# A change to a kernel

A Trainium2 kernel in Tile. Each change is traced through the code before it is run; then its result is given, and at the end why.

## The inputs

From the reference program:

~~~python
D_MODEL = 1024
BATCH = 1
SEQ = 512
DEPTH = 2
N_MIXERS = 2
N_A = (DEPTH + 1) // 2
N_B = DEPTH // 2
M_HEADS = 8
M_QK_DIM = 64
M_V_DIM = D_MODEL // M_HEADS
M_CHUNK = 64
M_F_BIAS_LO = 3.0
M_F_BIAS_HI = 6.0
M_IN_WIDTH = 2 * M_HEADS * M_QK_DIM + 2 * D_MODEL + 4 * M_HEADS
DILATED_GROUPS = ((128, 1), (512, 4), (2048, 16))
N_GROUPS = len(DILATED_GROUPS)
A_HEADS = 8
A_HEAD_DIM = D_MODEL // A_HEADS
A_IN_WIDTH = N_GROUPS * 3 * A_HEADS * A_HEAD_DIM
ROPE_DIM = A_HEAD_DIM // 4
ROPE_THETA = 500000.0
NEG_INF = -1e30
FFN_HIDDEN = -(-(8 * D_MODEL) // (3 * 256)) * 256
PLE_DIM = 256
EPS = 1e-6
kernel_name = "hybrid_mlstm_dilated_attn_encoder"
_first_inputs = setup_inputs
_narrow_inputs = setup_inputs
~~~

The reference program's inputs, by name, type and shape:

~~~text
x: float32 [1, 512, 1024]
p: float32 [2, 1, 512, 256]
positions: int32 [1, 512]
norm_mix: float32 [2, 1024]
a_w_in: float32 [1, 1024, 3104]
a_gate_bias: float32 [1, 32]
a_head_norm: float32 [1, 8, 128]
a_w_out: float32 [1, 1024, 1024]
b_w_in: float32 [1, 1024, 9216]
b_w_out: float32 [1, 1024, 1024]
norm_ffn: float32 [2, 1024]
w_gate: float32 [2, 1024, 2816]
w_up: float32 [2, 1024, 2816]
w_down: float32 [2, 2816, 1024]
norm_ple: float32 [2, 1024]
ple_gate: float32 [2, 1024, 1024]
ple_proj: float32 [2, 256, 1024]
final_norm: float32 [1024]
~~~

## The kernel

This version passes the check below.

~~~python
import math
from contextlib import ExitStack
import numpy as np
import concourse.bass as bass
import concourse.tile as tile
from concourse import mybir
from concourse._compat import with_exitstack
from concourse.masks import make_identity
F32 = mybir.dt.float32
F32R = mybir.dt.float32r
I32 = mybir.dt.int32
AF = mybir.ActivationFunctionType
ALU = mybir.AluOpType
AX = mybir.AxisListType
PSUM = bass.MemoryType.PSUM
DRAM = bass.MemoryType.DRAM
S, D, P = 512, 1024, 128
KT = D // P
NH = 8
FF = 2816
JT = FF // P
EPS = 1e-6
NEG = -1e30
WST = 3
@with_exitstack
def encoder_kernel(
    ctx: ExitStack,
    tc: tile.TileContext,
    x: bass.AP,
    p: bass.AP,
    positions: bass.AP,
    norm_mix: bass.AP,
    a_w_in: bass.AP,
    a_gate_bias: bass.AP,
    a_head_norm: bass.AP,
    a_w_out: bass.AP,
    b_w_in: bass.AP,
    b_w_out: bass.AP,
    norm_ffn: bass.AP,
    w_gate: bass.AP,
    w_up: bass.AP,
    w_down: bass.AP,
    norm_ple: bass.AP,
    ple_gate: bass.AP,
    ple_proj: bass.AP,
    final_norm: bass.AP,
    out: bass.AP,
    stop: str = "",
    dbg=None,
):
    nc = tc.nc
    V, A, G, T = nc.vector, nc.scalar, nc.gpsimd, nc.tensor
    cst = ctx.enter_context(tc.tile_pool(name="cst", bufs=1))
    up = ctx.enter_context(tc.tile_pool(name="up", bufs=1))
    wp = ctx.enter_context(tc.tile_pool(name="wp", bufs=1))
    sm = ctx.enter_context(tc.tile_pool(name="sm", bufs=1))
    pp = ctx.enter_context(tc.tile_pool(name="pp", bufs=1, space=PSUM))
    dr = ctx.enter_context(tc.tile_pool(name="dr", bufs=1, space=DRAM))
    cnt = [0]
    def nm(s):
        cnt[0] += 1
        return f"{s}_{cnt[0]}"
    def ut(shape=(P, S), dt=F32, tag="u", bufs=62):
        return up.tile(list(shape), dt, tag=tag, name=nm(tag), bufs=bufs)
    def small(shape, tag, bufs=2, dt=F32):
        return sm.tile(list(shape), dt, tag=tag, name=nm(tag), bufs=bufs)
    def ps(tag="pj", shape=(P, S), bufs=3):
        return pp.tile(list(shape), F32, tag=tag, name=nm(tag), bufs=bufs)
    def f(t):
        return t.bitcast(F32)
    def a_tile(t, i):
        return t[:, i * P:(i + 1) * P]
    def b_tile(t, r):
        return t[:, r::4]
    def tok_b(t):
        return t.rearrange("p (u r) -> p r u", r=4)
    def b_ord(t):
        return t.rearrange("p (r u) -> p r u", r=4)
    def wload(src, r0, nk, c0, ncol=256):
        stg = wp.tile([P, KT, 256], F32, tag="wst", name=nm("wst"), bufs=WST)
        nc.sync.dma_start(
            stg[:, :nk, :ncol],
            src[r0:r0 + nk * P, c0:c0 + ncol].rearrange("(k p) c -> p k c", p=P))
        return stg
    def wsplit(src, shape, eng=V):
        hi = wp.tile(list(shape), F32R, tag="wh", name=nm("wh"), bufs=3)
        lo = wp.tile(list(shape), F32R, tag="wl", name=nm("wl"), bufs=3)
        A.copy(hi, src)
        eng.tensor_tensor(lo, src, f(hi), op=ALU.subtract)
        return hi, lo
    def wcols(stg, nk, c, eng=V):
        return wsplit(stg[:, :nk, c * P:(c + 1) * P], (P, nk, P), eng)
    def mm3(o, ah, al, bh, bl, start, stop_):
        T.matmul(o, ah, bh, start=start, stop=False)
        T.matmul(o, ah, bl, start=False, stop=False)
        T.matmul(o, al, bh, start=False, stop=stop_)
    ident = cst.tile([P, P], F32, name="ident")
    make_identity(nc, ident)
    ones = cst.tile([P, 1], F32, name="ones")
    V.memset(ones, 1.0)
    warm = small((P, 1), "warm", 1)
    A.copy(warm, ones)
    hT = [cst.tile([P, S], F32, name=f"hT{k}") for k in range(KT)]
    NW_MIX, NW_FFN, NW_PLE, NW_HEAD = 0, 16, 32, 48
    nrow, nrow2 = ut((16, P)), ut((40, P))
    nw = cst.tile([P, 56], F32, name="nw")
    def norm_cols(rows, c0):
        t = ps("s", (P, rows.shape[0]), 3)
        T.transpose(t, rows, ident[:rows.shape[0], :rows.shape[0]])
        V.tensor_copy(nw[:, c0:c0 + rows.shape[0]], t)
    xt = [[None] * 2 for _ in range(4)]
    for hf in range(2):
        for i in range(4):
            if 4 * hf + i == 2:
                nc.sync.dma_start(nrow, norm_mix.rearrange("l (k p) -> (l k) p", p=P))
            t = ut()
            nc.sync.dma_start(t, x[0, i * P:(i + 1) * P, hf * 512:(hf + 1) * 512])
            xt[i][hf] = t
    for idx, src in enumerate((norm_ffn, norm_ple)):
        nc.sync.dma_start(nrow2[16 * idx:16 * idx + 16, :], src.rearrange("l (k p) -> (l k) p", p=P))
    nc.sync.dma_start(nrow2[32:40, :], a_head_norm.rearrange("l k p -> (l k) p"))
    norm_cols(nrow, 0)
    class Norm:
        def __init__(self, wcol):
            self.wcol = wcol
            self.xh, self.xl = [], []
            self.q = None
            self.rcol = None
        def add(self, k, square=True):
            h = hT[k]
            w = nw[:, self.wcol + k:self.wcol + k + 1]
            hi, lo = ut(dt=F32R), ut(dt=F32R)
            A.activation(hi, h, AF.Copy, scale=w)
            V.scalar_tensor_tensor(lo, h, w, f(hi), op0=ALU.mult, op1=ALU.subtract)
            self.xh.append(hi)
            self.xl.append(lo)
            if square:
                self.square(k)
        def square(self, k):
            s = ut()
            A.activation(s, hT[k], AF.Square)
            if self.q is None:
                self.q = s
            else:
                (G if k < KT - 1 else V).tensor_tensor(self.q, self.q, s, op=ALU.add)
        def stats(self, btiles=False):
            sp = ps("s", (P, 8), 3)
            for i in range(4):
                T.matmul(sp[:, i:i + 1], a_tile(self.q, i), ones, start=True, stop=True)
                if btiles:
                    T.matmul(sp[:, 4 + i:5 + i], b_tile(self.q, i), ones, start=True, stop=True)
            self.rcol = rsqrt_cols(sp[:, :8 if btiles else 4], 8 if btiles else 4, 1.0 / D)
        def bcast(self, by_pe=False):
            if by_pe:
                bp = ps("s", (P, S), 3)
                for i in range(4):
                    T.matmul(bp[:, i * P:(i + 1) * P], self.rcol[:, i:i + 1].to_broadcast([P, P]), ident,
                             start=True, stop=True)
                self.rB = ut()
                V.tensor_copy(self.rB, bp)
                return
            d = dr.tile([S], F32, tag="rbd", name=nm("rbd"), bufs=2)
            nc.sync.dma_start(d.rearrange("(i p) -> p i", p=P), self.rcol[:, 0:4])
            self.rB = ut()
            nc.sync.dma_start(self.rB, d.partition_broadcast(P))
        def ra(self, i):
            return self.rcol[:, i:i + 1]
        def rb(self, r):
            return self.rcol[:, 4 + r:5 + r]
    nhalf = cst.tile([P, 8], F32, name="nhalf")
    G.memset(nhalf, -0.5)
    def rsqrt_cols(src, n, scale):
        ms = small((P, n), f"ms{n}")
        V.tensor_scalar(ms, src, scale, EPS, op0=ALU.mult, op1=ALU.add)
        r = small((P, n), f"rs{n}")
        t = small((P, n), f"rt{n}")
        G.tensor_tensor(r, ms, nhalf[:, :n], op=ALU.pow)
        G.tensor_tensor(t, r, r, op=ALU.mult)
        G.tensor_tensor(t, t, ms, op=ALU.mult)
        G.tensor_scalar(t, t, -0.5, 1.5, op0=ALU.mult, op1=ALU.add)
        G.tensor_tensor(r, r, t, op=ALU.mult)
        return r
    ssx = small((P, 2, 4), "ssx", 1)
    for hf in range(2):
        for i in range(4):
            t = ut()
            A.activation(t, xt[i][hf], AF.Square, accum_out=ssx[:, hf, i:i + 1])
    def done(tiles):
        for k, t in enumerate(tiles):
            nc.sync.dma_start(dbg[k * P:(k + 1) * P, :], t)
    NROW = 40
    keep = ut((NROW, S))
    G.memset(keep, 1.0)
    G.memset(keep[0:8].rearrange("p (i t) -> p i t", i=4)[:, :, 0:1], 0.0)
    G.memset(keep[32:40].rearrange("p (i t) -> p i t", i=4)[:, :, 127:128], 0.0)
    m = ut((NROW, S))
    c = ut((NROW, S))
    G.memset(m, 0.0)
    G.memset(c, 0.0)
    gs = cst.tile([NROW, 3, 4], F32, name="gs")
    G.memset(gs, 0.0)
    bm = ut()
    G.memset(bm, 0.0)
    n = Norm(NW_MIX)
    for k in range(KT):
        tp = ps("s", (P, S), 3)
        for r in range(4):
            T.transpose(tp[:, r * P:(r + 1) * P],
                        xt[r][k // 4][:, (k % 4) * P:(k % 4 + 1) * P], ident)
        V.tensor_copy(hT[k], tp)
        n.add(k, False)
        if k == 3:
            V.tensor_tensor(ssx[:, 0], ssx[:, 0], ssx[:, 1], op=ALU.add)
            n.rcol = rsqrt_cols(ssx[:, 0], 4, 1.0 / D)
    a_in = a_w_in[0]
    gsm = small((P, KT, 4, 8), "gsm", 1)
    nc.scalar.dma_start(gsm.rearrange("p k b c -> p k (b c)"),
                        a_in[:, 3072:3104].rearrange("(k p) c -> p k c", p=P))
    gst = wp.tile([P, KT, 256], F32, tag="wst", name="gst", bufs=WST)
    G.memset(gst[:, :, :P], 0.0)
    G.tensor_copy(gst[:, :, :P].rearrange("p k (b c) -> p k b c", b=4)[:, :, :, 0:8], gsm)
    gbias = cst.tile([NROW, 2], F32, name="gbias")
    G.memset(gbias, 0.0)
    for e in range(4):
        g0 = 32 * (e % 2)
        nc.scalar.dma_start(gbias[g0:g0 + 8, e // 2:e // 2 + 1],
                            a_gate_bias[:, 8 * e:8 * e + 8].rearrange("a e -> e a"))
    gh, gl = wcols(gst, KT, 0)
    gp = ps()
    for k in range(KT):
        mm3(gp, gh[:, k], gl[:, k], n.xh[k], n.xl[k], k == 0, k == KT - 1)
    n.bcast(by_pe=True)
    ig = ut((NROW, S))
    zf = ut((NROW, S))
    V.tensor_tensor(ig, gp[0:NROW], n.rB[0:NROW], op=ALU.mult)
    V.tensor_tensor(zf, gp[64:64 + NROW], n.rB[64:64 + NROW], op=ALU.mult)
    V.tensor_scalar(ig, ig, gbias[:, 0:1], None, op0=ALU.add)
    lf = ut((NROW, S))
    A.activation(lf, zf, AF.Abs, bias=gbias[:, 1:2])
    A.activation(lf, lf, AF.Exp, scale=-1.0)
    A.activation(lf, lf, AF.Ln, bias=1.0)
    V.tensor_scalar(zf, zf, gbias[:, 1:2], 0.0, op0=ALU.add, op1=ALU.min)
    V.tensor_tensor(lf, zf, lf, op=ALU.subtract)
    V.tensor_tensor_scan(c[0:8], keep[0:8], lf[0:8], 0.0, ALU.mult, ALU.add)
    V.tensor_tensor_scan(c[32:40, ::-1], keep[32:40, ::-1], lf[32:40, ::-1], 0.0, ALU.mult, ALU.add)
    V.tensor_tensor_scan(m[0:8], lf[0:8], ig[0:8], 0.0, ALU.add, ALU.max)
    V.tensor_tensor_scan(m[32:40, ::-1], lf[32:40, ::-1], ig[32:40, ::-1], 0.0, ALU.add, ALU.max)
    arow = ut((NROW, S))
    V.tensor_tensor(arow, c, m, op=ALU.subtract)
    ad = dr.tile([16, S], F32, name="ad")
    nc.sync.dma_start(ad[0:8], arow[0:8])
    nc.sync.dma_start(ad[8:16], arow[32:40])
    V.tensor_tensor(bm[0:NROW], ig, c, op=ALU.subtract)
    A.activation(bm[64:64 + NROW], m, AF.Exp, scale=-1.0)
    c4 = c.rearrange("p (i t) -> p i t", i=4)
    V.tensor_copy(gs[0:8, 0, :], c4[0:8, :, 127])
    V.tensor_copy(gs[32:40, 0, :], c4[32:40, :, 0])
    V.tensor_tensor(gs[0:8, 1, 0:3], gs[0:8, 0, 0:3], gs[0:8, 0, 1:4], op=ALU.add)
    V.tensor_tensor(gs[0:8, 2, 0:2], gs[0:8, 1, 0:2], gs[0:8, 0, 2:4], op=ALU.add)
    V.tensor_tensor(gs[32:40, 1, 1:4], gs[32:40, 0, 1:4], gs[32:40, 0, 0:3], op=ALU.add)
    V.tensor_tensor(gs[32:40, 2, 2:4], gs[32:40, 1, 2:4], gs[32:40, 0, 0:2], op=ALU.add)
    gx = ut((NROW, 12, NROW))
    V.tensor_tensor(gx, ident[:NROW, :NROW].unsqueeze(1).to_broadcast([NROW, 12, NROW]),
                    gs.rearrange("p d i -> p (d i)").unsqueeze(2).to_broadcast([NROW, 12, NROW]), op=ALU.mult)
    bcol = cst.tile([P, 5, 4, NROW], F32, name="bcol")
    amask = cst.tile([P, 2, P], F32, name="amask")
    G.memset(amask, 0.0)
    for d, sg in ((0, 1), (1, -1)):
        G.affine_select(out=amask[:, d, :], in_=amask[:, d, :], pattern=[[sg, P]], compare_op=ALU.is_ge,
                        fill=NEG, base=0, channel_multiplier=-sg)
    def rowload(src, c0, eng=V):
        stg = wload(src, 0, KT, c0)
        return [wsplit(stg[:, 4 * e:4 * e + 4, :], (P, 4, 256), eng) for e in range(2)]
    def rowproj(src, c0, xsl, evict, halves=None):
        halves = halves or rowload(src, c0)
        for i in range(4):
            o = ps("pj", (P, 256), 3)
            for k in range(KT):
                wh, wl = halves[k // 4]
                mm3(o, xsl(n.xh[k], i), xsl(n.xl[k], i), wh[:, k % 4], wl[:, k % 4], k == 0, k == KT - 1)
            evict(o, i)
    def pair_proj(pr):
        stg = wp.tile([P, KT, 256], F32, tag="wst", name=nm("wst"), bufs=WST)
        for e in range(2):
            nc.sync.dma_start(stg[:, :, e * P:(e + 1) * P],
                              a_in[:, 512 * e + P * pr:512 * e + P * pr + P].rearrange("(k p) c -> p k c", p=P))
        qk = []
        for e in range(2):
            wh, wl = wcols(stg, KT, e, V if pr else G)
            o = ps()
            for k in range(KT):
                mm3(o, wh[:, k], wl[:, k], n.xh[k], n.xl[k], k == 0, k == KT - 1)
            t = ut()
            V.tensor_tensor(t, o, n.rB, op=ALU.mult)
            for hh in range(2):
                own, oth = (slice(64 * g, 64 * g + 64) for g in (hh, 1 - hh))
                if e == 0:
                    hi, lo = ut(dt=F32R), ut(dt=F32R)
                    A.activation(hi[own], t[own], AF.Copy, scale=0.125)
                    A.activation(hi[oth], t[own], AF.Copy, scale=0.125)
                    V.scalar_tensor_tensor(lo[own], t[own], 0.125, f(hi[own]), op0=ALU.mult, op1=ALU.subtract)
                    V.scalar_tensor_tensor(lo[oth], t[own], 0.125, f(hi[own]), op0=ALU.mult, op1=ALU.subtract)
                    qk.append((hi, lo))
                else:
                    st = ut(dt=F32R)
                    A.copy(st[own], t[own])
                    V.tensor_tensor(st[oth], t[own], f(st[own]), op=ALU.subtract)
                    qk.append(st)
        vt = [ut((P, 2, P + 1)) for _ in range(4)]
        for i in range(4):
            G.memset(vt[i][:, :, P:P + 1], 1.0)
        rowproj(a_in, D + 256 * pr, a_tile, lambda o, i: A.activation(
            vt[i][:, :, 0:P], o.rearrange("p (h d) -> p h d", h=2), AF.Copy, scale=n.ra(i)),
            rowload(a_in, D + 256 * pr, V if pr else G))
        return qk, vt
    def gate_proj(pr):
        og = [ut((P, 2, 256)) for _ in range(2)]
        def o_evict(o, i):
            t = og[i // 2][:, i % 2]
            A.activation(t, o, AF.Sigmoid, scale=n.ra(i))
        rowproj(a_in, 2 * D + 256 * pr, a_tile, o_evict)
        return og
    late = {}
    def bcast_rows(h):
        rows = []
        for d in range(2):
            ab = ut()
            nc.sync.dma_start(ab, ad[8 * d + h].partition_broadcast(P))
            rows.append(ab.rearrange("p (i q) -> p i q", i=4))
        return rows
    mh, ml = [], []
    def mlstm_pair(pr, qk, vt):
        hs = [ut() for _ in range(2)]
        ssq = small((P, 2, 4), "ssq", 4)
        def weigh(hh):
            h = 2 * pr + hh
            rows = bcast_rows(h)
            (qh, ql), k = qk[hh], qk[2 + hh]
            pt = [[None] * 4, [None] * 4]
            for s in range(4):
                sp = ps("s", (P, S), 3)
                T.matmul(sp, k[:, s * P:(s + 1) * P], qh, start=True, stop=False)
                T.matmul(sp, k[:, s * P:(s + 1) * P], ql, start=False, stop=True)
                for d in range(2):
                    w = ut()
                    w4 = w.rearrange("p (i q) -> p i q", i=4)
                    e = 32 * d + h
                    late["pool"] = G.tensor_tensor(w4[:, s], rows[d][:, s], amask[:, d, :], op=ALU.add)
                    n_ = 3 - s if d == 0 else s
                    if n_:
                        js = slice(s + 1, 4) if d == 0 else slice(0, s)
                        g = bcol[:, 1:1 + n_, s, e] if d == 0 else bcol[:, n_:0:-1, s, e]
                        G.tensor_tensor(w4[:, js], rows[d][:, js], g.unsqueeze(2).to_broadcast([P, n_, P]), op=ALU.add)
                    lo, hi = (s * P, S) if d == 0 else (0, (s + 1) * P)
                    A.activation(w[:, lo:hi], w[:, lo:hi], AF.Exp, bias=bcol[:, 0, s, e:e + 1])
                    V.tensor_tensor(w[:, lo:hi], w[:, lo:hi], sp[:, lo:hi], op=ALU.mult)
                    pt[d][s] = w
            return pt
        def values_of(hh, pt):
            h = 2 * pr + hh
            for j in range(4):
                o = ps("o", (P, 2, P + 1), 2)
                for d in range(2):
                    ks = list(range(0, j + 1)) if d == 0 else list(range(j, 4))
                    for s in ks:
                        T.matmul(o[:, d, :], pt[d][s][:, j * P:(j + 1) * P], vt[s][:, hh, :],
                                 start=s == ks[0], stop=s == ks[-1])
                den = small((P, 2), "den", 4)
                V.scalar_tensor_tensor(den, o[:, :, P], -1.0, bcol[:, 4, j, h::32], op0=ALU.mult, op1=ALU.max)
                V.tensor_tensor(den, o[:, :, P], den, op=ALU.max)
                V.reciprocal(den, den)
                dst = hs[hh][:, j * P:(j + 1) * P]
                A.activation(dst, o[:, 0, 0:P], AF.Copy, scale=den[:, 0:1])
                V.scalar_tensor_tensor(dst, o[:, 1, 0:P], den[:, 1:2], dst, op0=ALU.mult, op1=ALU.add)
                sq = small((P, P), "sq", 2)
                A.activation(sq, dst, AF.Square, accum_out=ssq[:, hh, j:j + 1])
        pts = [weigh(0), weigh(1)]
        for hh in range(2):
            values_of(hh, pts[hh])
        return hs, ssq
    def finish_pair(pr, hs, ssq, og):
        rn = rsqrt_cols(ssq.rearrange("p h i -> p (h i)"), 8, 1.0 / P)
        for hh in range(2):
            h = 2 * pr + hh
            tp = ps("s", (P, S), 3)
            for j in range(4):
                dst = hs[hh][:, j * P:(j + 1) * P]
                V.scalar_tensor_tensor(dst, dst, rn[:, 4 * hh + j:4 * hh + j + 1],
                                       og[j // 2][:, j % 2, hh * P:hh * P + P], op0=ALU.mult, op1=ALU.mult)
                T.transpose(a_tile(tp, j), dst, ident)
            w = nw[:, NW_HEAD + h:NW_HEAD + h + 1]
            hi, lo = ut(dt=F32R), ut(dt=F32R)
            A.activation(hi, tp, AF.Copy, scale=w)
            V.scalar_tensor_tensor(lo, tp, w, f(hi), op0=ALU.mult, op1=ALU.subtract)
            mh.append(hi)
            ml.append(lo)
    first = pair_proj(0)
    norm_cols(nrow2, 16)
    bp = ps("s", (P, 4, P), 3)
    for i in range(4):
        T.transpose(bp[:, i, :], bm[:, i * P:(i + 1) * P], ident)
    A.copy(bcol[:, 0], bp[:, :, 0:NROW])
    A.copy(bcol[:, 4], bp[:, :, 64:64 + NROW])
    gb = ps("s", (P, 3, 4 * NROW), 3)
    T.matmul(gb.rearrange("p d e -> p (d e)"), ones[:NROW].to_broadcast([NROW, P]),
             gx.rearrange("p a b -> p (a b)"), start=True, stop=True)
    V.tensor_copy(bcol[:, 1:4].rearrange("p d i e -> p (d i e)"), gb.rearrange("p d e -> p (d e)"))
    cells = [mlstm_pair(pr, *(pair_proj(pr) if pr else first)) for pr in range(4)]
    ogs = [gate_proj(0)]
    for pr in range(4):
        if pr < 3:
            ogs.append(gate_proj(pr + 1))
        finish_pair(pr, *cells[pr], ogs[pr])
    def colproj(src, xh, xl, nk, evict, ncols):
        for c2 in range(ncols // 256):
            o = [ps(), ps()]
            for k0 in range(0, nk, KT):
                kn = min(KT, nk - k0)
                st = wload(src, k0 * P, kn, 256 * c2)
                for cc in range(2):
                    wh, wl = wcols(st, kn, cc)
                    for k in range(kn):
                        mm3(o[cc], wh[:, k], wl[:, k], xh[k0 + k], xl[k0 + k],
                            k0 + k == 0, k0 + k == nk - 1)
                    if k0 + kn == nk:
                        evict(o[cc], 2 * c2 + cc)
    def residual(nxt):
        def ev(o, k):
            V.tensor_tensor(hT[k], o, hT[k], op=ALU.add)
            nxt.add(k)
        return ev
    nf = Norm(NW_FFN)
    colproj(a_w_out[0], mh, ml, KT, residual(nf), D)
    if stop == "mix0":
        return done(hT)
    nf.stats()
    nf.bcast()
    def ffn(l, n, nxt, rows=True):
        ah, al = [], []
        for j2 in range(JT // 2):
            sg = wload(w_gate[l], 0, KT, 256 * j2)
            su = wload(w_up[l], 0, KT, 256 * j2)
            for cc in range(2):
                og_ = ps()
                wh, wl = wcols(sg, KT, cc)
                for k in range(KT):
                    mm3(og_, wh[:, k], wl[:, k], n.xh[k], n.xl[k], k == 0, k == KT - 1)
                gt = ut()
                V.tensor_tensor(gt, og_, n.rB, op=ALU.mult)
                A.activation(gt, gt, AF.Silu)
                ou = ps("o", (P, S), 2)
                wh, wl = wcols(su, KT, cc)
                for k in range(KT):
                    mm3(ou, wh[:, k], wl[:, k], n.xh[k], n.xl[k], k == 0, k == KT - 1)
                u = ut()
                V.tensor_tensor(u, ou, n.rB, op=ALU.mult)
                V.tensor_tensor(u, u, gt, op=ALU.mult)
                hi, lo = ut(dt=F32R), ut(dt=F32R)
                A.copy(hi, u)
                V.tensor_tensor(lo, u, f(hi), op=ALU.subtract)
                ah.append(hi)
                al.append(lo)
        pt = ple_in(l)
        colproj(w_down[l], ah, al, JT, residual(nxt), D)
        if rows:
            nxt.stats()
            nxt.bcast()
        return pt
    def ple_in(l):
        rows = []
        for r in range(4):
            t = ut((P, 256))
            nc.sync.dma_start(t, p[l, 0, r * P:(r + 1) * P, :])
            rows.append(t)
        ph, pl = [], []
        for k in range(2):
            tp = ps("s", (P, S), 3)
            for r in range(4):
                T.transpose(tp[:, r * P:(r + 1) * P], rows[r][:, k * P:(k + 1) * P], ident)
            hi, lo = ut(dt=F32R), ut(dt=F32R)
            A.copy(hi, tp)
            V.tensor_tensor(lo, tp, f(hi), op=ALU.subtract)
            ph.append(hi)
            pl.append(lo)
        return ph, pl
    def ple(l, n, nxt, pt):
        ph, pl = pt
        pend = {}
        def ev(o, k):
            t = ut()
            V.tensor_tensor(t, o, n.rB, op=ALU.mult)
            A.activation(t, t, AF.Sigmoid)
            c2, cc = k // 2, k % 2
            if cc == 0:
                pend["w"] = wload(ple_proj[l], 0, 2, 256 * c2)
            wh, wl = wcols(pend["w"], 2, cc)
            o2 = ps("s", (P, S), 3)
            for kk in range(2):
                mm3(o2, wh[:, kk], wl[:, kk], ph[kk], pl[kk], kk == 0, kk == 1)
            V.tensor_tensor(t, t, o2, op=ALU.mult)
            V.tensor_tensor(hT[k], t, hT[k], op=ALU.add)
            nxt.add(k)
        colproj(ple_gate[l], n.xh, n.xl, KT, ev, D)
        nxt.stats(btiles=True)
        nxt.bcast()
    with tc.issue_after(late["pool"].ins):
        ROPE = 32
        inv = (500000.0 ** (-np.arange(0, ROPE, 2, dtype=np.float64) / ROPE)).astype(np.float32)
        frow = small((1, 32), "frow", 1)
        for e in range(16):
            G.memset(frow[:, e::16], float(inv[e]))
        fps = ps("s", (32, 1), 3)
        T.matmul(fps, frow, ones[0:1, :], start=True, stop=True)
        fcol = small((32, 1), "fcol", 1)
        V.tensor_copy(fcol, fps)
        pi = ut((32, S), I32)
        nc.gpsimd.dma_start(pi, positions[0].partition_broadcast(32))
        ang = ut((32, S))
        V.tensor_copy(ang, pi)
        V.tensor_scalar(ang, ang, fcol, None, op0=ALU.mult)
        MAGIC = 1.5 * 2.0 ** 23
        C1 = 6.28125
        C2 = float(np.float32(np.round((2 * math.pi - C1) * 2 ** 21) / 2 ** 21))
        C3 = float(np.float32(2 * math.pi - C1 - C2))
        sgn = cst.tile([32, 1], F32, name="sgn")
        G.memset(sgn, 1.0)
        G.memset(sgn[0:16], -1.0)
        def trig(t, shift):
            kq = ut((32, S))
            V.tensor_scalar(kq, ang, 1.0 / (2 * math.pi), shift / (2 * math.pi), op0=ALU.mult, op1=ALU.add)
            V.tensor_scalar(kq, kq, MAGIC, None, op0=ALU.add)
            V.tensor_scalar(kq, kq, -MAGIC, None, op0=ALU.add)
            V.scalar_tensor_tensor(t, kq, -C1, ang, op0=ALU.mult, op1=ALU.add)
            V.scalar_tensor_tensor(t, kq, -C2, t, op0=ALU.mult, op1=ALU.add)
            V.scalar_tensor_tensor(t, kq, -C3, t, op0=ALU.mult, op1=ALU.add)
            if shift:
                V.tensor_scalar(t, t, shift, None, op0=ALU.add)
            lim = 3.1415925
            V.tensor_scalar(t, t, lim, -lim, op0=ALU.min, op1=ALU.max)
            A.activation(t, t, AF.Sin)
        RS = cst.tile([32, S], F32, name="RS")
        RC = cst.tile([P, S], F32, name="RC")
        trig(RS, 0.0)
        trig(RC[0:32], math.pi / 2)
        gA = cst.tile([P, 3, 2, P], F32, name="gA")
        G.memset(gA, 0.0)
        for e in range(3):
            blk = gA[:, e, 0]
            G.affine_select(out=blk, in_=blk, pattern=[[1, P]], compare_op=ALU.is_ge,
                            fill=NEG, base=64, channel_multiplier=-1)
            G.affine_select(out=blk, in_=blk, pattern=[[-1, P]], compare_op=ALU.is_ge,
                            fill=NEG, base=64, channel_multiplier=1)
            lf_, rt_ = gA[:, e, 1, 64:P], gA[:, e, 1, 0:64]
            if e == 0:
                G.memset(lf_, NEG)
            else:
                G.affine_select(out=lf_, in_=lf_, pattern=[[1, 64]], compare_op=ALU.is_ge,
                                fill=NEG, base=0, channel_multiplier=-1)
            if e == 2:
                G.memset(rt_, NEG)
            else:
                G.affine_select(out=rt_, in_=rt_, pattern=[[-1, 64]], compare_op=ALU.is_ge,
                                fill=NEG, base=64 - P, channel_multiplier=1)
        gB = cst.tile([P, 2, P], F32, name="gB")
        G.tensor_copy(gB[:, 0], gA[:, 0, 0])
        cls = small((4, P), "cls", 1)
        G.memset(cls, 1.0)
        G.affine_select(out=cls, in_=cls, pattern=[[0, 32], [1, 4]], compare_op=ALU.is_equal,
                        fill=0.0, base=0, channel_multiplier=-1)
        cps = ps("s", (P, P), 3)
        T.matmul(cps, cls, cls, start=True, stop=True)
        V.tensor_scalar(gB[:, 1], cps, -NEG, NEG, op0=ALU.mult, op1=ALU.add)
    def swap(src, nq, to_b):
        d = dr.tile([S, nq], F32, tag=f"swd{nq}", name=nm("swd"), bufs=3)
        va = d.rearrange("(i p) q -> p i q", p=P)
        vb = d.rearrange("(u r) q -> u r q", r=4)
        o = small((P, 4, nq), f"swo{nq}", 3)
        nc.sync.dma_start(va if to_b else vb, src)
        nc.sync.dma_start(o, vb if to_b else va)
        return o
    npl = Norm(NW_PLE)
    pt = ffn(0, nf, npl)
    if stop == "ffn0":
        return done(hT)
    n1 = Norm(NW_MIX + 8)
    ple(0, npl, n1, pt)
    if stop == "ple0":
        return done(hT)
    n = n1
    rB = n.rB
    V.scalar_tensor_tensor(RS, RS, sgn, rB[0:32], op0=ALU.mult, op1=ALU.mult)
    V.tensor_tensor(RC[0:32], RC[0:32], rB[0:32], op=ALU.mult)
    A.copy(RC[32:64], rB[32:64])
    A.copy(RC[64:P], rB[64:P])
    b_in = b_w_in[0]
    SC = P ** -0.5
    def col(g, s, h):
        return ((g * 3 + s) * NH + h) * P
    def rope_evict(o, dst, b_layout):
        view = tok_b if b_layout else (lambda t: t)
        V.tensor_tensor(dst, view(o), view(RC), op=ALU.mult)
        sh = ut((32, S))
        V.stream_shuffle(sh, o[0:32], [(e + 16) % 32 for e in range(32)])
        G.tensor_tensor(sh, sh, RS, op=ALU.mult)
        G.tensor_tensor(dst[0:32], dst[0:32], view(sh), op=ALU.add)
    def values(pr):
        vs = []
        for g in range(3):
            t = [ut((P, 2, 256)) for _ in range(2)]
            scl = n.ra if g == 0 else n.rb
            rowproj(b_in, col(g, 2, 2 * pr), a_tile if g == 0 else b_tile, lambda o, i: A.activation(
                t[i // 2][:, i % 2], o, AF.Copy, scale=scl(i)))
            vs.append([t[i // 2][:, i % 2] for i in range(4)])
        t = [ut((P, 2, 256)) for _ in range(2)]
        side = [t[i // 2][:, i % 2] for i in range(4)]
        for i in range(4):
            if i < 3:
                G.tensor_copy(side[i][0:64], vs[0][i + 1][0:64])
            else:
                G.memset(side[i][0:64], 0.0)
            if i > 0:
                G.tensor_copy(side[i][64:P], vs[0][i - 1][64:P])
            else:
                G.memset(side[i][64:P], 0.0)
        vs.append(side)
        return vs
    def qk_head(h):
        res = {}
        for g in range(3):
            for s in range(2):
                c0 = col(g, s, h)
                stg = wp.tile([P, KT, 256], F32, tag="wst", name=nm("wst"), bufs=WST)
                nc.sync.dma_start(stg[:, :, :P], b_in[:, c0:c0 + P].rearrange("(k p) c -> p k c", p=P))
                wh, wl = wcols(stg, KT, 0)
                o = ps("o", (P, S), 2) if h == 0 and g + s == 1 else ps()
                for k in range(KT):
                    mm3(o, wh[:, k], wl[:, k], n.xh[k], n.xl[k], k == 0, k == KT - 1)
                if g == 0 and s == 1:
                    t = ut()
                    rope_evict(o, t, False)
                    t4 = t.rearrange("p (i t) -> p i t", i=4)
                    kh, kl = ([ut((P, 2, 256), F32R) for _ in range(2)] for _ in range(2))
                    for b, i0, ni, c0, w, i1, c1 in ((0, 0, 2, 0, P, 0, 0), (1, 0, 2, 0, P, 2, 0),
                                                     (0, 0, 2, P, 64, 1, 0), (1, 0, 1, P, 64, 3, 0),
                                                     (0, 1, 1, 192, 64, 0, 64), (1, 0, 2, 192, 64, 1, 64)):
                        d = (slice(None), slice(i0, i0 + ni), slice(c0, c0 + w))
                        z = t4[:, i1:i1 + ni, c1:c1 + w]
                        A.copy(kh[b][d], z)
                        G.tensor_tensor(kl[b][d], z, f(kh[b][d]), op=ALU.subtract)
                    for kk in (kh, kl):
                        G.memset(f(kk[1])[:, 1, P:192], 0.0)
                        G.memset(f(kk[0])[:, 0, 192:256], 0.0)
                    t = (kh, kl)
                elif g == 0:
                    t = ut()
                    rope_evict(o, t, False)
                    hi, lo = ut(dt=F32R), ut(dt=F32R)
                    A.copy(hi, t)
                    V.tensor_tensor(lo, t, f(hi), op=ALU.subtract)
                    t = (hi, lo)
                else:
                    t = ut()
                    rope_evict(o, b_ord(t), True)
                res[g, s] = t
        return res
    def scores(qk):
        pA = [ut((P, 2, 256)) for _ in range(2)]
        pB = [ut((P, 2, 256)) for _ in range(2)]
        mx = small((P, 2, 4), "mx", 2)
        st = small((P, 4, 2), "st", 2)
        dB = small((P, 4), "dB", 2)
        ng = small((P, 2, 4), "ng", 2)
        (qh, ql), (kh, kl) = qk[0, 0], qk[0, 1]
        for i in range(4):
            o = ps("s", (P, 256), 3)
            mm3(o, a_tile(qh, i), a_tile(ql, i), kh[i // 2][:, i % 2], kl[i // 2][:, i % 2], True, True)
            e = 0 if i == 0 else (2 if i == 3 else 1)
            V.tensor_tensor_reduce(pA[i // 2][:, i % 2], o, gA[:, e].rearrange("p s t -> p (s t)"),
                                   1.0, -3e38, ALU.add, ALU.max, mx[:, 0, i:i + 1])
        for r in range(4):
            o = ps("s", (P, 256), 3)
            for g in (1, 2):
                T.matmul(o[:, (g - 1) * P:g * P], qk[g, 0][:, r * P:(r + 1) * P],
                         qk[g, 1][:, r * P:(r + 1) * P], start=True, stop=True)
            V.tensor_tensor_reduce(pB[r // 2][:, r % 2], o, gB.rearrange("p s q -> p (s q)"),
                                   1.0, -3e38, ALU.add, ALU.max, mx[:, 1, r:r + 1])
        V.tensor_scalar(ng, mx, -SC, None, op0=ALU.mult)
        V.tensor_copy(st[:, :, 0], ng[:, 0])
        for i in range(4):
            A.activation(pA[i // 2][:, i % 2], pA[i // 2][:, i % 2], AF.Exp, bias=ng[:, 0, i:i + 1],
                         scale=SC, accum_out=st[:, i, 1:2])
            A.activation(pB[i // 2][:, i % 2], pB[i // 2][:, i % 2], AF.Exp, bias=ng[:, 1, i:i + 1],
                         scale=SC, accum_out=dB[:, i:i + 1])
        so = swap(st, 2, True)
        e2 = small((P, 2, 4), "e2", 2)
        mn = small((P, 4), "mn", 2)
        V.tensor_tensor(mn, so[:, :, 0], ng[:, 1], op=ALU.min)
        V.tensor_tensor(e2[:, 0], so[:, :, 0], mn, op=ALU.subtract)
        V.tensor_tensor(e2[:, 1], ng[:, 1], mn, op=ALU.subtract)
        A.activation(e2, e2, AF.Exp, scale=-1.0)
        dn = small((P, 2, 4), "dn", 2)
        V.tensor_tensor(dn[:, 0], e2[:, 0], so[:, :, 1], op=ALU.mult)
        V.tensor_tensor(dn[:, 1], e2[:, 1], dB, op=ALU.mult)
        V.tensor_tensor(dn[:, 0], dn[:, 0], dn[:, 1], op=ALU.add)
        V.reciprocal(dn[:, 0], dn[:, 0])
        V.tensor_tensor(e2, e2, dn[:, 0:1].to_broadcast([P, 2, 4]), op=ALU.mult)
        sa = swap(e2[:, 0].unsqueeze(2), 1, False)
        aA = sa[:, :, 0]
        for b in range(2):
            V.tensor_tensor(pA[b], pA[b], aA[:, 2 * b:2 * b + 2].unsqueeze(2).to_broadcast([P, 2, 256]),
                            op=ALU.mult)
            V.tensor_tensor(pB[b], pB[b], e2[:, 1, 2 * b:2 * b + 2].unsqueeze(2).to_broadcast([P, 2, 256]),
                            op=ALU.mult)
        return pA, pB
    def attend(pr, probs, vs):
        o = [ps("o", (P, S), 2) for _ in range(2)]
        def turned(e, bi):
            src, sel = probs[e][bi // 2], bi % 2
            tp = ps("s", (P, S), 3)
            for i in range(4):
                T.transpose(tp[:, i * P:(i + 1) * P], src[i // 2][:, i % 2, sel * P:(sel + 1) * P], ident)
            pt = ut()
            if bi % 2:
                V.tensor_copy(pt, tp)
            else:
                A.copy(pt, tp)
            return pt
        def product(e, bi, pt):
            vv = vs[(0, 3, 1, 2)[bi]]
            for i in range(4):
                T.matmul(a_tile(o[e], i) if bi < 2 else b_tile(o[e], i), vv[i][:, e * P:(e + 1) * P],
                         pt[:, i * P:(i + 1) * P], start=bi == 0 and i == 0, stop=bi == 3 and i == 3,
                         skip_group_check=True)
        todo = []
        for bi in range(4):
            for e in range(2):
                todo.append((e, bi, turned(e, bi)))
                if len(todo) > 3:
                    product(*todo.pop(0))
        for t in todo:
            product(*t)
        for e in range(2):
            hi, lo = ut(dt=F32R), ut(dt=F32R)
            A.copy(hi, o[e])
            V.tensor_tensor(lo, o[e], f(hi), op=ALU.subtract)
            mh.append(hi)
            ml.append(lo)
    mh, ml = [], []
    for pr in range(NH // 2):
        qks = [qk_head(2 * pr + e) for e in range(2)]
        pr_ = [scores(qk) for qk in qks]
        vs = values(pr)
        attend(pr, pr_, vs)
    nf = Norm(NW_FFN + 8)
    colproj(b_w_out[0], mh, ml, KT, residual(nf), D)
    if stop == "mix1":
        return done(hT)
    nf.stats()
    nf.bcast()
    npl = Norm(NW_PLE + 8)
    pt = ffn(1, nf, npl, rows=False)
    if stop == "ffn1":
        return done(hT)
    n = npl
    ph, pl = pt
    fnb = []
    for hf in range(2):
        t = ut()
        nc.sync.dma_start(t, final_norm[hf * 512:(hf + 1) * 512].partition_broadcast(P))
        fnb.append(t)
    def rows_load(src, r0, nk, hf):
        stg = wp.tile([P, 4, 512], F32, tag="wst", name=nm("wst"), bufs=WST)
        nc.sync.dma_start(stg[:, :nk], src[r0:r0 + nk * P, hf * 512:(hf + 1) * 512].rearrange("(k p) c -> p k c", p=P))
        return stg[:, :nk]
    def pair_split(src):
        hi, lo = wsplit(src, (P, 2, 512))
        return [(hi[:, k], lo[:, k]) for k in range(2)]
    def tile_split(src, nk):
        parts = []
        for k in range(nk):
            hi, lo = ut(dt=F32R), ut(dt=F32R)
            A.copy(hi, src[:, k])
            V.tensor_tensor(lo, src[:, k], f(hi), op=ALU.subtract)
            parts.append((hi, lo))
        return parts
    pw = [pair_split(rows_load(ple_proj[1], 0, 2, 0))]
    st = [rows_load(ple_gate[1], 512 * e, 4, 0) for e in range(2)]
    gw = [pair_split(st[0][:, 0:2]) + pair_split(st[0][:, 2:4]) + tile_split(st[1], 4)]
    ss = small((P, 4, 3), "ss", 1)
    mss = small((P, 4), "mslast", 1)
    hs = [[] for _ in range(4)]
    for hf in range(2):
        for i in range(4):
            ms, hh = mss[:, i:i + 1], hs[i]
            parts = 2 if hf == 1 and i == 3 else 1
            w = 512 // parts
            o2 = ps("s", (P, S), 3)
            for k in range(2):
                mm3(o2, a_tile(ph[k], i), a_tile(pl[k], i), *pw[hf][k], k == 0, k == 1)
            tp = ps("o", (P, S), 2)
            o = [ps("pj", (P, w), 3) for _ in range(parts)]
            t, sq = ut(), ut()
            def turn():
                for k in range(4):
                    T.transpose(tp[:, k * P:(k + 1) * P], a_tile(hT[4 * hf + k], i), ident)
            if parts == 2:
                turn()
            for c in range(parts):
                for k in range(KT):
                    if k == KT - 1 and parts == 1:
                        turn()
                    wh, wl = gw[hf][k]
                    cs = slice(w * c, w * c + w)
                    mm3(o[c], a_tile(n.xh[k], i), a_tile(n.xl[k], i), wh[:, cs], wl[:, cs], k == 0, k == KT - 1)
            if n.rcol is None:
                n.stats()
            for c in range(parts):
                cs = slice(w * c, w * c + w)
                A.activation(t[:, cs], o[c], AF.Sigmoid, scale=n.ra(i))
                V.tensor_tensor(t[:, cs], t[:, cs], o2[:, cs], op=ALU.mult)
                V.tensor_tensor(t[:, cs], t[:, cs], tp[:, cs], op=ALU.add)
                e = hf + c
                A.activation(sq[:, cs], t[:, cs], AF.Square, accum_out=ss[:, i, e:e + 1])
                V.tensor_scalar(ms, ss[:, i, e:e + 1], ms if e else D * EPS, None, op0=ALU.add)
            V.tensor_tensor(t, t, fnb[hf], op=ALU.mult)
            hh.append(t)
            if hf == 0:
                if i == 0:
                    pw.append(tile_split(rows_load(ple_proj[1], 0, 2, 1), 2))
                    gw.append([])
                    for e in range(2):
                        gw[1] += tile_split(rows_load(ple_gate[1], 512 * e, 4, 1), 4)
                continue
            r, nt = small((P, 1), "rlast", 2), small((P, 1), "ntlast", 2)
            G.tensor_tensor(r, ms, nhalf[:, 0:1], op=ALU.pow)
            V.tensor_scalar(nt, r, r, ms, op0=ALU.mult, op1=ALU.mult)
            V.tensor_scalar(nt, nt, -0.5 * 32, 1.5 * 32, op0=ALU.mult, op1=ALU.add)
            V.tensor_tensor(r, r, nt, op=ALU.mult)
            for e in range(2):
                if e:
                    V.tensor_scalar(hh[e], hh[e], r, None, op0=ALU.mult)
                else:
                    A.activation(hh[e], hh[e], AF.Copy, scale=r)
                nc.sync.dma_start(out[0, i * P:(i + 1) * P, e * 512:(e + 1) * 512], hh[e])
_INS = ['x', 'p', 'positions', 'norm_mix', 'a_w_in', 'a_gate_bias', 'a_head_norm', 'a_w_out', 'b_w_in',
        'b_w_out', 'norm_ffn', 'w_gate', 'w_up', 'w_down', 'norm_ple', 'ple_gate', 'ple_proj', 'final_norm']
_OUTS = [((1, 512, 1024), 'float32')]
def kernel(**inputs):
    import numpy as _np
    import concourse.bacc as _bacc
    import concourse.tile as _tile
    from concourse import mybir as _mybir
    from concourse.bass_utils import run_bass_kernel_spmd as _run
    nc = _bacc.Bacc("TRN2", target_bir_lowering=False, num_devices=1)
    arrays, args = {}, []
    for name in _INS:
        a = _np.ascontiguousarray(inputs[name])
        arrays[f"in_{name}_dram"] = a
        args.append(nc.dram_tensor(f"in_{name}_dram", a.shape, _mybir.dt.from_np(a.dtype), kind="ExternalInput").ap())
    for i, (shape, dtype) in enumerate(_OUTS):
        dt = _mybir.dt.from_np(_np.dtype(dtype))
        args.append(nc.dram_tensor(f"out_{i}_dram", shape, dt, kind="ExternalOutput").ap())
    with _tile.TileContext(nc) as tc:
        encoder_kernel(tc, *args)
    r = _run(nc, [arrays], core_ids=[0])
    got = tuple(r.results[0][f"out_{i}_dram"] for i in range(len(_OUTS)))
    return got[0]
~~~

## The check

Each version is built for the chip and then run in the instruction-level simulator with its race detector on. The run must end, and the outputs must be finite and agree with the reference within bounds. A version can fail by a data race, a semaphore race, a deadlock, NaN or inf, wrong values, a read of memory that it has not written, or a refusal by the build. The simulator fills memory that was never written with NaN and refuses most reads of bytes that still belong to an earlier tile. Tile gives a tile its slot at its first write; tiles of one tag take their slots in the order in which the code first writes them, while other ready work may be reordered; a deadlock over slots is found when the kernel is built.

## Change 1, to the kernel above

~~~diff
--- before.py
+++ after.py
@@ -60,7 +60,7 @@
     def nm(s):
         cnt[0] += 1
         return f"{s}_{cnt[0]}"
-    def ut(shape=(P, S), dt=F32, tag="u", bufs=62):
+    def ut(shape=(P, S), dt=F32, tag="u", bufs=54):
         return up.tile(list(shape), dt, tag=tag, name=nm(tag), bufs=bufs)
     def small(shape, tag, bufs=2, dt=F32):
         return sm.tile(list(shape), dt, tag=tag, name=nm(tag), bufs=bufs)
~~~

### Trace

1. The diff has one hunk. The default of `ut` goes from `bufs=62` to `bufs=54`. That is the slot count of tag `"u"` in pool `up`; every `ut(...)` call uses it. Shapes, PSUM tags, weight tags, indices and engines are unaltered.

2. Space. The largest `"u"` tiles are `(P, S)` and `(P, 2, 256)`, both 2048 bytes per partition; `(NROW, 12, NROW)` is 1920 and `(P, 2, P + 1)` is 1032. The ring shrinks from 62 x 2048 = 126976 to 54 x 2048 = 110592 bytes, so the space total only goes down. No refusal for space arises here.

3. Do fewer slots put stale data under a reader? A tile takes its slot only after the releases of the earlier occupant, which depend on all its accessors, and Tile generates those waits. So a shortage shows up as waiting. The question becomes whether some point needs more than 54 tiles at once.

4. mLSTM stage, first estimate. `n.xh`, `n.xl` hold 8 + 8 = 16 and `n.rB` 1. One pair holds q `hi`/`lo` 4, k `st` 2 and `vt` 4. `weigh` gives 8 `w` tiles per head, 16 for both, with two row tiles per head. In pair 3, `hs` of pairs 0 to 2 add 6, since `gate_proj` comes later. That gives 16 + 1 + 10 + 16 + 6 = 49, plus 2 rows for the head being weighed: 51. The new `hs` come after the rows are read. The stage is tight but this count stays within 54.

5. FFN stage, layer 0. Live at entry: `nf.xh` and `nf.xl`, filled by `self.xh.append(hi)` and `self.xl.append(lo)`, are 16 tiles, and `self.rB = ut()` is 1. Each of the 22 column blocks allocates, by order of first write, `gt`, `u`, `hi`, `lo`. The pair `hi`, `lo` goes to `ah`, `al` and, once `lo` is written, is read only by `colproj(w_down[l], ah, al, JT, ...)`.

6. Can `ah`/`al` go early? `colproj` runs `for c2 in range(ncols // 256)`, four passes, each reading all 22 pairs. Every accumulation reaches `nk - 1` = 21 before `evict`, and the outputs share the three `pj` slots, so the fourth pass reads pair 0 only after the first pass finished with pair 21. No pair frees before all exist.

7. Counts by block j before its `gt`: 16 + 1 + 2j.
   - j = 0: 17 live; `gt`, `u`, `hi`, `lo` bring it to 21, then `gt` and `u` free.
   - j = 10: 37 live, peak 41.
   - j = 17: 51 live. `gt` makes 52 and `u` 53. `hi` makes 54, once `gt` can be released after `V.tensor_tensor(u, u, gt, op=ALU.mult)`; `lo` takes that freed slot. After the block 53 remain.
   - j = 18: 53 live, `gt` takes slot 54, and `u` would be the 55th.

8. Can anything free a slot for `u` of j = 18? `gt` of j = 18 is read by the multiply that writes `u`, so it stays. The 36 tiles of `ah`/`al` stay by step 6. `rB` is read by the very write `V.tensor_tensor(u, ou, n.rB, op=ALU.mult)`. Only the 16 input tiles remain as candidates.

9. Could the matmuls run ahead and finish with `n.xh`/`n.xl`? Their last readers are the matmuls into `ou` of j = 21. `ou = ps("o", (P, S), 2)` has two slots: j = 18 and j = 19 fill them. `ou` of j = 20 needs `ou` of j = 18 released, and its reader is the blocked write of `u`. So blocks 20 and 21 cannot be computed and each of the eight k tiles, high and low, keeps a pending reader. The cycle closes: `u`18 waits for a slot, slots wait for matmuls of `ou`20 and `ou`21, those wait for `ou`18 to be read, and that read writes `u`18.

10. Did 62 slots escape the same cycle? At j = 21 there are 59 live, `gt` 60, `u` 61. The `ou` matmuls of j = 21 finish before `u` is written, so the inputs release and `hi`, `lo` fit. The old number closes there; 54 does not.

11. Later stages, briefly: layer 1 calls the same `ffn` with the same 16 inputs and 44 outputs, and the 44 plus 16 alone is 60. No operand, dtype or PSUM use was changed, so no race or value fault is introduced by the hunk.

12. Weighing. The wait cycle at block 18 of `ffn(0, ...)` follows from the fixed order of first writes, whatever ready work is moved. Nothing numerical precedes it, because a slot deadlock is found at the build. Forecast: deadlock over tag `"u"`.

Verdict before the run: it deadlocks (chance of passing: 2 in 100).

### Result

The version deadlocked.

~~~text
DeadlockException: Deadlock detected!
Tile u_753_4389 (needed by I-4390, InstTensorTensor from kernel.py::456) is waiting for a slot of tag 'u' of pool 'up' (bufs=54); all of that tag's slots are held by u_484_2684, u_485_2685, u_489_2719, u_490_2720, u_497_2759, u_498_2760, u_502_2795, u_503_2796, u_510_2835, u_511_2836, u_515_2871, u_516_2872, u_523_2911, u_524_2912, u_528_2947, u_529_2948, u_536_2970, u_556_3132, u_557_3133, u_566_3200, u_567_3201, u_578_3272, u_579_3273, u_588_3340, u_589_3341, u_600_3412, u_601_3413, u_610_3480, u_611_3481, u_622_3552, u_623_3553, u_632_3620, u_633_3621, u_644_3692, u_645_3693, u_654_3760, u_ [cut]
Tile o_772_4500 (needed by I-4505, InstMatmult from kernel.py::94) is waiting for a slot of tag 'o' of pool 'pp' (bufs=2); all of that tag's slots are held by o_750_4360, o_760_4428.
Tile wst_823_4811 (needed by I-4812, InstDMACopy from kernel.py::81) is waiting for a slot of tag 'wst' of pool 'wp' (bufs=3); all of that tag's slots are held by wst_800_4632, wst_805_4690, wst_810_4748.
Tile wh_803_4662 (needed by I-4664, InstTensorCopy from kernel.py::88) is waiting for a slot of tag 'wh' of pool 'wp' (bufs=3); all of that tag's slots are held by wh_773_4501, wh_783_4569, wh_801_4634.
Tile pj_798_4630 (needed by I-4638, InstMatmult from kernel.py::94) is waiting for a slot of tag 'pj' of pool 'pp' (bufs=3); all of that tag's slots are held by pj_756_4396, pj_768_4468, pj_778_4536.
If the tiles on a line above must be live at the same time, raise bufs= for their tag or give some of them another tag.
  line 863, in kernel: with _tile.TileContext(nc) as tc:
~~~

## Trying a fix

Steps 7 to 9 found it. u_753 is `u` of block 18 behind bufs=54; o_772 is `ou` of block 20, blocked by o_750 and o_760 of blocks 18 and 19. The holder list is cut. Block 19's `u` must become writable, so `gt` and `u` need separate slots.

~~~diff
--- before.py
+++ after.py
@@ -446,5 +446,5 @@
                 for k in range(KT):
                     mm3(og_, wh[:, k], wl[:, k], n.xh[k], n.xl[k], k == 0, k == KT - 1)
-                gt = ut()
+                gt = ut(tag="gu", bufs=4)
                 V.tensor_tensor(gt, og_, n.rB, op=ALU.mult)
                 A.activation(gt, gt, AF.Silu)
@@ -453,5 +453,5 @@
                 for k in range(KT):
                     mm3(ou, wh[:, k], wl[:, k], n.xh[k], n.xl[k], k == 0, k == KT - 1)
-                u = ut()
+                u = ut(tag="gu", bufs=4)
                 V.tensor_tensor(u, ou, n.rB, op=ALU.mult)
                 V.tensor_tensor(u, u, gt, op=ALU.mult)
~~~

After block 17, tag "u" holds 17 + 36 = 53 tiles. `gt` and `u` of blocks 18 and 19 fit the four new slots, so `ou` of 20 and 21 can run and release the 16 inputs. Space is 58 x 2048 = 118784 bytes, below 126976. In `w_down`, 44 + 4 leave six slots; `nxt.add` may wait, but the matmuls need no new "u" tile. A miscount in a later stage is the remaining risk. Chance of passing: 88 in 100.

The patched version passed the check.

The patched version passed in the simulator and was not run on a chip. The patch cures the fault for the check, in both `ffn` calls. It gives back four of the eight slots' space, 8192 bytes, and limits `gt` and `u` together to four live tiles. "`gt` and `u` need separate slots" is too strong: by count, 57 slots under tag "u" would also serve. The run does not prove that exactly four are needed.

## Why change 1 failed

The deciding rule is that a tile waits for a slot until all accessors of its earlier occupant have finished. The message shows the waits for held slots, and the stated check gives the order of first writes; the counts come from the code. Before the change, 62 slots covered the 57 that the feed-forward stage must hold at once before the inputs can be released: 17 for the inputs and `rB`, 38 for `ah`/`al` of blocks 0 to 18, and 2 for `gt` and `u` of block 19.

On a chip. The build stops while the instructions are being ordered, so no program exists and nothing reaches a chip.

The trace in hindsight. The forecast of the trace was right, and steps 7 to 9 decided it.

Step 9 is too broad in "blocks 20 and 21 cannot be computed". Their gate outputs pj_768 and pj_778 already hold slots; the up products are what is stuck, which is still enough to pin the inputs.

Step 10's 59, 60 and 61 are upper counts. Up products need no `gt` slot, so the inputs may be released before `gt` of block 21. For the same reason step 11's 60 is not a number that must be live at once: the inputs may be gone before the last of the 44 outputs is written. Step 7's peaks of 21 and 41 are one too high: `gt` is last read by the multiply that `hi` and `lo` wait for, so it need not be live beside `lo`. Nothing turns on it.

The first result settles step 4's doubt, since ordering got past the mLSTM stage with 54 slots. The patched version keeps `bufs=54` for tag "u" and passed, so the later stages fit that ring too.

To carry over. When a shared tag loses slots, count the tiles pinned at each stage. Then check whether the write that lacks a slot is also the reader whose release lets the pinned tiles' last readers run, here through the two-slot PSUM tag.
